# A change to a kernel

A Trainium2 kernel in Tile for eight cores. Each change is traced through the code before it is run; then its result is given, and at the end why.

## The inputs

From the reference program:

~~~python
D_MODEL = 1024
BATCH = 1
SEQ = 1024
DEPTH = 1
GDN_HEADS = 4
GDN_DK = 128
GDN_DV = 128
GDN_CONV = 4
GDN_CHUNK = 64
NSA_HEADS = 8
NSA_KV_HEADS = 2
NSA_DH = 64
CMP_BLOCK = 32
CMP_STRIDE = 16
CMP_HIDDEN = 256
SEL_BLOCK = 64
SEL_TOPK = 16
SEL_Q_BLOCK = 64
WINDOW = 512
WIN_Q_BLOCK = 128
FORCE_SCORE = 1e9
D_FF = 2816
FFN_CONV = 3
DN_ALPHA = (2 * DEPTH) ** 0.25
DN_BETA = (8 * DEPTH) ** -0.25
LN_EPS = 1e-5
RMS_EPS = 1e-6
GDN_QK = GDN_HEADS * GDN_DK
GDN_VW = GDN_HEADS * GDN_DV
NSA_QW = NSA_HEADS * NSA_DH
NSA_KVW = NSA_KV_HEADS * NSA_DH
IN_SIZES = (GDN_QK, GDN_QK, GDN_VW, GDN_VW, GDN_HEADS, GDN_HEADS,
            NSA_QW, NSA_KVW, NSA_KVW, NSA_KVW, NSA_KVW, NSA_KVW, NSA_KVW, 3 * NSA_HEADS,
            2 * D_MODEL)
D_IN = sum(IN_SIZES)
IN_SPLIT = [int(v) for v in np.cumsum(IN_SIZES)[:-1]]
kernel_name = "hybrid_gdn_nsa_convffn_deepnorm"
~~~

The reference program's inputs, by name, type and shape, before any split over the cores:

~~~text
x: bfloat16 [1, 1024, 1024]
w_in: bfloat16 [1, 1024, 5408]
gdn_conv_w: bfloat16 [1, 4, 1536]
gdn_a_log: bfloat16 [1, 4]
gdn_dt_bias: bfloat16 [1, 4]
gdn_norm_w: bfloat16 [1, 128]
cmp_pos_k: bfloat16 [1, 32, 64]
cmp_w1_k: bfloat16 [1, 2048, 256]
cmp_w2_k: bfloat16 [1, 256, 64]
cmp_pos_v: bfloat16 [1, 32, 64]
cmp_w1_v: bfloat16 [1, 2048, 256]
cmp_w2_v: bfloat16 [1, 256, 64]
w_branch_gdn: bfloat16 [1, 512, 1024]
w_branch_nsa: bfloat16 [1, 512, 1024]
w_out: bfloat16 [1, 1024, 1024]
ln1_g: bfloat16 [1, 1024]
ln1_b: bfloat16 [1, 1024]
w_up: bfloat16 [1, 1024, 5632]
ffn_conv_w: bfloat16 [1, 3, 5632]
w_down: bfloat16 [1, 2816, 1024]
ln2_g: bfloat16 [1, 1024]
ln2_b: bfloat16 [1, 1024]
~~~

## The kernel

This version passes the check below.

~~~python
import numpy as np
import ml_dtypes
import concourse.bass as bass
import concourse.tile as tile
from concourse import mybir
BF = mybir.dt.bfloat16
F32 = mybir.dt.float32
AF = mybir.ActivationFunctionType
ALU = mybir.AluOpType
AX = mybir.AxisListType
GROUPS = [list(range(8))]
NEG = -1e30
ALPHA = 2.0 ** 0.25
FG = [(0, 6), (6, 6), (12, 5), (17, 5)]
def input_shard_spec():
    return {}
def _consts():
    i = np.arange(128)
    P, C = i[:, None], i[None, :]
    ident = (P == C).astype(np.float32)
    half = (P // 64) == (C // 64)
    parts = {}
    parts["ident"] = ident
    parts["mcn"] = np.where(C > P, NEG, 0.0)
    parts["mct"] = np.where(C < P, NEG, 0.0)
    parts["mfn"] = np.where(C <= P, NEG, 0.0)
    parts["mft"] = np.where(P <= C, NEG, 0.0)
    q = np.arange(1024)
    n = np.arange(64)
    ok = (16 * n[None, :] + 31 <= q[:, None]) & (n[None, :] < 63)
    cn = np.where(ok, 0.0, NEG)
    parts["ccn"] = cn.reshape(8, 128, 64).transpose(1, 0, 2).reshape(128, 512)
    ct = np.full((128, 1024), NEG)
    ct[:64] = cn.T
    parts["cct"] = ct
    for lv in range(6):
        b = 1 << lv
        m = ((P // (2 * b)) == (C // (2 * b))) & ((C // b) % 2 == 1) & ((P // b) % 2 == 0) & half
        parts["lv%d" % lv] = m.astype(np.float32)
    parts["mean"] = np.full((128, 128), 1.0 / 1024)
    parts["rms"] = np.full((128, 2), 1.0 / 128)
    fl = np.ones((128, 16))
    fl[:, 0] = 0
    parts["flag"] = fl
    cb_off, cols, o = {}, [], 0
    for k, v in parts.items():
        cb_off[k] = (o, v.shape[1])
        cols.append(v)
        o += v.shape[1]
    cb = np.ascontiguousarray(np.concatenate(cols, 1)).astype(ml_dtypes.bfloat16)
    f = {}
    f["identf"] = ident
    f["cum"] = ((P <= C) & half).astype(np.float32)
    f["tot"] = half.astype(np.float32)
    f["p0"] = np.repeat((i < 64).astype(np.float32)[:, None], 128, 1)
    f["p1"] = np.repeat((i >= 64).astype(np.float32)[:, None], 128, 1)
    f["mq"] = np.where((P <= C) & half, 0.0, NEG)
    f["ma"] = np.where((P < C) & half, 0.0, NEG)
    f["hm"] = np.stack([(i < 64), (i >= 64)], 1).astype(np.float32)
    f["mhalf"] = np.full((128, 16), -0.5)
    cf_off, cols, o = {}, [], 0
    for k, v in f.items():
        cf_off[k] = (o, v.shape[1])
        cols.append(v)
        o += v.shape[1]
    cf = np.ascontiguousarray(np.concatenate(cols, 1)).astype(np.float32)
    return cb, cb_off, cf, cf_off
def kernel(tc, ins, outs, dbg=None):
    nc = tc.nc
    V, S, G, T = nc.vector, nc.scalar, nc.gpsimd, nc.tensor
    cb_np, cbo, cf_np, cfo = _consts()
    cb_d = nc.inline_tensor(cb_np)
    cf_d = nc.inline_tensor(cf_np)
    from contextlib import ExitStack
    st = ExitStack()
    with st:
        P = st.enter_context(tc.sbuf_pool(name="P", bufs=1))
        AR = st.enter_context(tc.sbuf_pool(name="AR", bufs=1))
        R = st.enter_context(tc.sbuf_pool(name="R", bufs=2))
        PA = st.enter_context(tc.psum_pool(name="PA", bufs=3))
        PN = st.enter_context(tc.psum_pool(name="PN", bufs=1))
        PB = st.enter_context(tc.psum_pool(name="PB", bufs=2))
        cur = [0]
        def arena(name, shape, dt, at=None):
            n = int(np.prod(shape[1:])) * (2 if dt == BF else 4)
            n = (n + 31) // 32 * 32
            if at is None:
                at = cur[0]
                cur[0] += n
            return AR.tile(shape, dt, name=name, offset=at)
        def pa(shape, dt=F32):
            return PA.tile(shape, dt, name="pa", tag="pa")
        def pn(shape, dt=F32):
            return PN.tile(shape, dt, name="pn", tag="pn")
        def pb(shape, dt=F32):
            return PB.tile(shape, dt, name="pb", tag="pb")
        pid_sp = nc.sync.partition_id()
        pid_v = nc.vector.partition_id()
        def col(off, size, mult, div=1):
            e = pid_sp if div == 1 else pid_sp // div
            return bass.ds(e * mult + off, size)
        NCB = cb_np.shape[1] - 128
        cb = P.tile([128, NCB], BF, name="cb")
        cf = P.tile([128, cf_np.shape[1]], F32, name="cf")
        idt = P.tile([128, 128], BF, name="idt")
        def CB(k):
            o, n = cbo[k]
            return cb[:, o - 128:o - 128 + n]
        def CF(k):
            o, n = cfo[k]
            return cf[:, o:o + n]
        ident = idt[:]
        wbr = arena("wbr", [128, 8, 1024], BF)
        wout = arena("wout", [128, 8, 1024], BF)
        gs_at = cur[0]
        gsrc = arena("gsrc", [128, 8, 3, 130], BF)
        gr_at = cur[0]
        grecv = arena("grecv", [128, 8, 3, 130], BF)
        og_at = cur[0]
        cur[0] += 2080
        or_at = cur[0]
        org = arena("org", [64, 8, 130], BF)
        cur[0] += 32
        va = arena("va", [128, 2, 8, 65], BF)
        gth = arena("gth", [128, 8, 3], F32)
        E0 = cur[0]
        wup = [None] * 4
        wt = arena("wt", [128, 8, 840], BF)
        wmix = arena("wmix", [128, 8, 256], BF)
        xT = arena("xT", [128, 8, 1026], BF)
        xs_at = cur[0]
        xs = arena("xs", [128, 8, 1024], BF)
        w1 = arena("w1", [128, 2, 16, 256], BF, at=xs_at)
        cur[0] = max(cur[0], E0 + 49152)
        E_end = cur[0]
        win = ins["w_in"]
        def ld(dst, src, eng=None):
            (eng or nc.sync).dma_start(out=dst, in_=src)
        def lw(c0, n, sl, dst=None):
            d = (wt if dst is None else dst)
            ld(d[:, :, c0:c0 + n], win[0, :, sl].rearrange("(k p) c -> p k c", p=128))
        xr = ins["x"][0].rearrange("(b p) d -> p b d", p=128)
        nc.scalar.dma_start(out=idt[:], in_=cb_d[:, 0:128])
        for i in range(4):
            ld(xs[:, 2 * i:2 * i + 2, :], xr[:, 2 * i:2 * i + 2, :], nc.scalar if i == 1 else nc.sync)
        lw(128, 128, col(512, 128, 128, 2))
        lw(0, 128, col(0, 128, 128, 2))
        lw(320, 64, col(1024, 64, 64))
        lw(256, 64, col(1536, 64, 64))
        cwq = P.tile([128, 4], BF, name="cwq")
        cwk = P.tile([128, 4], BF, name="cwk")
        cwv = P.tile([128, 4], BF, name="cwv")
        cw = ins["gdn_conv_w"]
        ld(cwq[:], cw[0, :, col(0, 128, 128, 2)].rearrange("j c -> c j"))
        ld(cwk[:], cw[0, :, col(512, 128, 128, 2)].rearrange("j c -> c j"))
        ld(cwv[64:128, :], cw[0, :, col(1024, 64, 64)].rearrange("j c -> c j"))
        lw(704, 64, col(2952, 64, 64, 4))
        lw(768, 64, col(3208, 64, 64, 4))
        lw(832, 1, col(2048, 1, 1, 2))
        lw(833, 1, col(2052, 1, 1, 2))
        lw(834, 3, col(3336, 3, 3))
        sc2 = P.tile([128, 2], BF, name="sc2")
        ld(sc2[:, 0:1], ins["gdn_a_log"][0:1, col(0, 1, 1, 2)].broadcast_to([128, 1]))
        ld(sc2[:, 1:2], ins["gdn_dt_bias"][0:1, col(0, 1, 1, 2)].broadcast_to([128, 1]))
        nw = P.tile([64, 1], BF, name="nw")
        ld(nw[:], ins["gdn_norm_w"][0:1, bass.ds((pid_sp % 2) * 64, 64)].rearrange("o c -> c o"))
        ld(cf[:], cf_d[:, :])
        lw(384, 64, col(2056, 64, 64))
        lw(448, 64, col(2824, 64, 64, 4))
        lw(512, 64, col(3080, 64, 64, 4))
        lw(576, 64, col(2568, 64, 64, 4))
        lw(640, 64, col(2696, 64, 64, 4))
        ld(cb[:], cb_d[:, 128:])
        lw(0, 128, col(3360, 128, 128), wmix)
        lw(128, 128, col(4384, 128, 128), wmix)
        w2 = P.tile([128, 2, 2, 128], BF, name="w2")
        G.memset(w2[:], 0.0)
        pe = P.tile([128, 2, 16], BF, name="pe")
        for i, sfx in enumerate("kv"):
            for par in range(2):
                ld(pe[par * 64:par * 64 + 64, i, :], ins["cmp_pos_" + sfx][0].rearrange("(l t) d -> t d l", t=2)[par])
            ld(w2[:, i, :, 0:64], ins["cmp_w2_" + sfx][0].rearrange("(k p) d -> p k d", p=128))
        def sl(n, o=0):
            return slice(o + n * 512, o + (n + 1) * 512)
        V.memset(xT[:, :, 0:2], 0.0)
        for b in range(8):
            p = pa([128, 8, 128], BF)
            for k in range(8):
                T.transpose(p[:, k, :], xs[:, b, k * 128:(k + 1) * 128], ident)
            dst = xT[:, :, 2 + b * 128:2 + (b + 1) * 128]
            if b % 2:
                S.copy(dst, p[:])
            else:
                V.tensor_copy(dst, p[:])
        for i, sfx in enumerate("kv"):
            ld(w1[:, i, :, :], ins["cmp_w1_" + sfx][0].rearrange("(l q) h -> q l h", q=128))
        frow = R.tile([66, 2, 128], BF, name="frow", tag="frow", bufs=1)
        ld(frow[:], ins["ffn_conv_w"][0].rearrange("j (t p) -> (j t) p", p=128).rearrange("(a q) p -> q a p", q=66))
        lrow = R.tile([8, 2, 128], BF, name="lrow", tag="lrow", bufs=1)
        ld(lrow[:, 0, :], ins["ln1_g"][0].rearrange("(t p) -> t p", p=128))
        ld(lrow[:, 1, :], ins["ln1_b"][0].rearrange("(t p) -> t p", p=128))
        for r in range(2):
            src = ins["w_branch_gdn" if r == 0 else "w_branch_nsa"][0].rearrange("(k p) c -> p k c", p=128)
            ld(wbr[:, r * 4:r * 4 + 4, :], src)
        ld(wout[:], ins["w_out"][0].rearrange("(k p) c -> p k c", p=128))
        wu = ins["w_up"][0].rearrange("(k p) c -> p k c", p=128)
        def ldup(g):
            t0, n = FG[g]
            for r in range(2):
                for h in range(2):
                    ld(wup[g][:, 4 * h:4 * h + 4, r, :],
                       wu[:, 4 * h:4 * h + 4, r * 2816 + t0 * 128:r * 2816 + (t0 + n) * 128])
        cwf = P.tile([128, 12], F32, name="cwf")
        V.memset(cwf[:], 0.0)
        V.tensor_copy(cwf[:, 0:4], cwq[:])
        V.tensor_copy(cwf[:, 4:8], cwk[:])
        V.tensor_copy(cwf[64:128, 8:12], cwv[64:128, :])
        nwf = P.tile([64, 1], F32, name="nwf")
        V.tensor_scalar(nwf[:], nw[:], 0.5, None, ALU.mult)
        scf = P.tile([128, 2], F32, name="scf")
        V.tensor_copy(scf[:], sc2[:])
        osg = arena("osg", [64, 8, 130], BF)
        G.memset(osg[:, 0, 0:2], 0.0)
        g1_at = cur[0]
        diag = arena("diag", [128, 12, 128], BF)
        for i in range(12):
            V.tensor_scalar(diag[:, i, :], ident, cwf[:, i:i + 1], None, ALU.mult)
        kp_at = cur[0]
        kpT = arena("kpT", [128, 1028], BF)
        qpT = arena("qpT", [128, 1028], BF)
        vp_at = cur[0]
        vpT = arena("vpT", [128, 1028], BF)
        V.memset(kpT[:, 0:3], 0.0)
        V.memset(qpT[:, 0:3], 0.0)
        G.memset(vpT[:], 0.0)
        G.memset(gsrc[:, 0, :, 0:2], 0.0)
        G.memset(gsrc[64:128, :, 2, :], 0.0)
        V.memset(va[:, :, :, 64:65], 1.0)
        N0 = E_end + 41408
        ncur = [N0]
        def arn(name, shape, dt):
            n = int(np.prod(shape[1:])) * (2 if dt == BF else 4)
            at = ncur[0]
            ncur[0] += (n + 31) // 32 * 32
            return AR.tile(shape, dt, name=name, offset=at)
        def two(eng_v, dst, src):
            if eng_v:
                V.tensor_copy(dst, src)
            else:
                S.copy(dst, src)
        def f4(shape):
            return R.tile(shape, F32, name="f4", tag="f4", bufs=4)
        def bc(t, n, m=8):
            return t.unsqueeze(2).broadcast_to([128, m, n])
        def bc4(a):
            return a.unsqueeze(1).broadcast_to([128, 4, 128])
        def proj(w, c0, evac, m=128):
            for n in range(2):
                p = pa([128, 512])
                for k in range(8):
                    T.matmul(p[0:m, :], w[:, k, c0:c0 + m], xT[:, k, 2 + n * 512:2 + (n + 1) * 512],
                             start=(k == 0), stop=(k == 7))
                evac(n, p)
        def projb(w, c0, evac, m=128):
            p = pb([128, 1024])
            for n in range(2):
                for k in range(8):
                    T.matmul(p[0:m, sl(n)], w[:, k, c0:c0 + m], xT[:, k, 2 + n * 512:2 + (n + 1) * 512],
                             start=(k == 0), stop=(k == 7))
                    if k % 2:
                        if k == 7:
                            evac(n, p[:, sl(n)])
                        yield 0.53
        def a2a(snd, rcv):
            with tc.collective(replica_groups=GROUPS, shared_outs=[rcv], sems=1) as cc:
                (r_,) = cc.sems
                cc.remote_dma_broadcast_einops(rcv, snd, remote_sem=r_, rearrange="R p S c -> S p R c")
                cc.wait_inc(r_, 16, acquire=[rcv])
        def exchange(src_rows, snd, rcv):
            p = pa([64, 8, 128], BF)
            for b in range(8):
                T.transpose(p[:, b, :], src_rows[:, b, :], ident)
            V.tensor_copy(snd[:, 0:4, 2:130], p[:, 0:4, :])
            S.copy(snd[:, 4:8, 2:130], p[:, 4:8, :])
            V.tensor_copy(snd[:, 1:8, 0:2], p[:, 0:7, 126:128])
            a2a(snd[:], rcv[:])
        ma_at = E_end + 67712
        def main():
            proj(wt, 128, lambda n, p: two(n, kpT[:, sl(n, 3)], p[:]))
            proj(wt, 0, lambda n, p: two(n, qpT[:, sl(n, 3)], p[:]))
            def ev_zv(n, p):
                S.copy(vpT[64:128, sl(n, 3)], p[64:128, :])
                th = f4([64, 512])
                S.activation(th[:], p[0:64, :], AF.Tanh, scale=0.5)
                V.scalar_tensor_tensor(th[:], th[:], 1.0, p[0:64, :], ALU.add, ALU.mult)
                G.tensor_scalar(gsrc[0:64, n * 4:n * 4 + 4, 2, 2:130],
                                th[:].rearrange("p (s c) -> p s c", s=4), nwf[:], None, ALU.mult)
            kq_at = cur[0]
            kqr = [arena("kqr%d" % i, [128, 8, 128], BF) for i in range(2)]
            ss = arena("ss", [128, 2, 8], F32)
            rn = arena("rn", [128, 2, 8], F32)
            def conv(i):
                src, d0, r = (kpT, 4, kqr[0]) if i == 0 else (qpT, 0, kqr[1])
                for hf in range(2):
                    hs = slice(4 * hf, 4 * hf + 4)
                    p = pa([128, 4, 128])
                    for b in range(4):
                        for j in range(4):
                            o = (hf * 4 + b) * 128 + j
                            T.matmul(p[:, b, :], src[:, o:o + 128], diag[:, d0 + j, :], start=(j == 0), stop=(j == 3))
                    th = f4([128, 4, 128])
                    S.activation(th[:], p[:], AF.Tanh, scale=0.5)
                    V.scalar_tensor_tensor(r[:, hs, :], th[:], 1.0, p[:], ALU.add, ALU.mult)
                    S.activation(th[:], r[:, hs, :], AF.Square)
                    V.tensor_reduce(ss[:, i, hs], th[:], AX.X, ALU.add)
                V.tensor_scalar(ss[:, i, :], ss[:, i, :], 4e-6, None, ALU.add)
                G.tensor_tensor(rn[:, i, :], ss[:, i, :], CF("mhalf")[:, 0:8], ALU.pow)
                if i:
                    V.tensor_scalar(rn[:, 1, :], rn[:, 1, :], 128.0 ** -0.5, None, ALU.mult)
            conv(0)
            sm = arena("sm", [128, 8, 5], F32)
            for b3 in range(0, 8, 3):
                nb = min(3, 8 - b3)
                p = pa([128, nb, 133])
                for b in range(nb):
                    bb = b3 + b
                    for k in range(8):
                        T.matmul(p[:, b, :], xT[:, k, 2 + bb * 128:2 + (bb + 1) * 128], wt[:, k, 704:837],
                                 start=(k == 0), stop=(k == 7))
                V.tensor_copy(sm[:, b3:b3 + nb, :], p[:, :, 128:133])
                S.copy(va[:, 0, b3:b3 + nb, 0:64], p[:, :, 0:64])
                S.copy(va[:, 1, b3:b3 + nb, 0:64], p[:, :, 64:128])
            conv(1)
            nea = P.tile([128, 1], F32, name="nea")
            S.activation(nea[:], scf[:, 0:1], AF.Exp)
            x2 = arena("x2", [128, 16], F32)
            V.tensor_scalar(x2[:, 0:8], sm[:, :, 1], scf[:, 1:2], None, ALU.add)
            V.tensor_scalar(x2[:, 8:16], sm[:, :, 0], -1.0, None, ALU.mult)
            ab = arena("ab", [128, 16], F32)
            V.tensor_scalar(ab[:], x2[:], -1.0, None, ALU.mult)
            V.tensor_tensor(ab[:], ab[:], x2[:], ALU.min)
            S.activation(ab[:], ab[:], AF.Exp)
            lnv = arena("lnv", [128, 16], F32)
            S.activation(lnv[:], ab[:], AF.Ln, bias=1.0)
            sp = arena("sp", [128, 16], F32)
            V.scalar_tensor_tensor(sp[:], x2[:], 0.0, lnv[:], ALU.max, ALU.add)
            gg = arena("gg", [128, 8], F32)
            V.tensor_scalar(gg[:], sp[:, 0:8], nea[:], -1.0, ALU.mult, ALU.mult)
            proj(wt, 256, ev_zv)
            pg = pa([128, 4, 8])
            for i, nm in enumerate(("cum", "tot", "p0", "p1")):
                T.matmul(pg[:, i, :], CF(nm), gg[:], start=True, stop=True)
            gq = arena("gq", [128, 6, 8], F32)
            V.tensor_copy(gq[:, 0:4, :], pg[:])
            V.tensor_scalar(gq[:, 4, :], sp[:, 8:16], -1.0, None, ALU.mult)
            V.tensor_tensor(gq[:, 5, :], gq[:, 0, :], gq[:, 4, :], ALU.add)
            V.tensor_tensor(gq[:, 1, :], gq[:, 1, :], gq[:, 0, :], ALU.subtract)
            ge = arena("ge", [128, 6, 8], F32)
            S.activation(ge[:], gq[:], AF.Exp)
            kdf = arena("kdf", [128, 8, 2], F32)
            V.tensor_tensor(kdf[:], ge[:, 1, :].unsqueeze(2).broadcast_to([128, 8, 2]),
                            CF("hm").unsqueeze(1).broadcast_to([128, 8, 2]), ALU.mult)
            vbf = arena("vbf", [128, 8], F32)
            V.tensor_scalar(vbf[:], ge[:, 4, :], 0.5, None, ALU.mult)
            S.activation(gth[:], sm[:, :, 2:5], AF.Tanh, scale=0.5)
            V.tensor_scalar(gth[:], gth[:], 0.5, 0.5, ALU.mult, ALU.add)
            kn = arena("kn", [128, 8, 128], BF)
            qn = arena("qn", [128, 8, 128], BF)
            kT_at = cur[0]
            kT = arena("kT", [128, 8, 2, 128], BF)
            kde = arena("kde", [128, 8, 2, 128], BF, at=kp_at)
            qd = arena("qd", [128, 8, 128], BF)
            kvb = arena("kvb", [128, 8, 192], BF)
            DT = []
            dt_at = cur[0]
            for i, (row, mk) in enumerate(((0, "mq"), (5, "ma"))):
                dst = (kn, qn)[i]
                V.tensor_tensor(dst[:], kqr[i][:], bc(rn[:, i, :], 128), ALU.mult)
                if i:
                    yield 1.0
                p = pa([128, 8, 128], BF)
                for b in range(8):
                    T.transpose(p[:, b, :], dst[:, b, :], ident)
                S.copy(kT[:, :, i, :], p[:])
                d = arena("dt%d" % i, [128, 8, 128], BF)
                for hf in range(2):
                    pr = pa([128, 4, 128])
                    e = f4([128, 4, 128])
                    for b in range(4):
                        bb = hf * 4 + b
                        T.transpose(pr[:, b, :], gq[:, row, bb:bb + 1].broadcast_to([128, 128]), CF("identf"))
                    for b in range(4):
                        bb = hf * 4 + b
                        V.scalar_tensor_tensor(e[:, b, :], pr[:, b, :], gq[:, 0, bb:bb + 1], CF(mk), ALU.subtract, ALU.add)
                    S.activation(d[:, hf * 4:hf * 4 + 4, :], e[:], AF.Exp)
                DT.append(d)
                yield 1.0
            pv = pa([128, 8, 64])
            for b in range(8):
                for j in range(4):
                    T.matmul(pv[:, b, :], vpT[:, b * 128 + j:b * 128 + j + 128], diag[:, 8 + j, 64:128],
                             start=(j == 0), stop=(j == 3))
            thv = f4([128, 8, 64])
            S.activation(thv[:], pv[:], AF.Tanh, scale=0.5)
            V.scalar_tensor_tensor(thv[:], thv[:], 1.0, pv[:], ALU.add, ALU.mult)
            AT = arena("AT", [128, 8, 128], BF)
            QT = arena("QT", [128, 8, 128], BF)
            for hf in range(4):
                p = pa([128, 2, 2, 128])
                for b in range(2):
                    bb = hf * 2 + b
                    T.matmul(p[:, b, :, :], kT[:, bb, 0, :], kT[:, bb, :, :], start=True, stop=True)
                hs = slice(hf * 2, hf * 2 + 2)
                V.tensor_tensor(AT[:, hs, :], p[:, :, 0, :], DT[1][:, hs, :], ALU.mult)
                V.tensor_tensor(QT[:, hs, :], p[:, :, 1, :], DT[0][:, hs, :], ALU.mult)
                yield 0.5
            for par in range(2):
                G.tensor_tensor(kde[:, :, par, :], kn[:], bc(kdf[:, :, par], 128), ALU.mult)
            G.tensor_tensor(qd[:], qn[:], bc(ge[:, 0, :], 128), ALU.mult)
            G.tensor_tensor(kvb[:, :, 128:192], thv[:], bc(vbf[:], 64), ALU.mult)
            V.tensor_tensor(kvb[:, :, 0:128], kn[:], bc(ge[:, 5, :], 128), ALU.mult)
            Tm = arena("Tm", [128, 8, 128], BF, at=kq_at)
            Um = arena("Um", [128, 8, 128], BF, at=kq_at + 2048)
            for lv in range(6):
                xbs = []
                for hf in range(2):
                    hs = slice(hf * 4, hf * 4 + 4)
                    mt = R.tile([128, 4, 128], BF, name="mt", tag="mt", bufs=3)
                    V.tensor_tensor(mt[:], AT[:, hs, :], bc4(CB("lv%d" % lv)), ALU.mult)
                    px = pa([128, 4, 128])
                    for b in range(4):
                        T.matmul(px[:, b, :], mt[:, b, :], ident if lv == 0 else Tm[:, hf * 4 + b, :],
                                 start=True, stop=True)
                    if lv == 0:
                        V.tensor_tensor(Um[:, hs, :], bc4(ident), mt[:], ALU.subtract)
                        V.tensor_tensor(Tm[:, hs, :], bc4(ident), px[:], ALU.subtract)
                    else:
                        xb = R.tile([128, 4, 128], BF, name="xb", tag="xb", bufs=3)
                        S.copy(xb[:], px[:])
                        xbs.append(xb)
                yield 0.6
                for hf, xb in enumerate(xbs):
                    hs = slice(hf * 4, hf * 4 + 4)
                    if lv < 5:
                        py = pa([128, 4, 128])
                        for b in range(4):
                            T.matmul(py[:, b, :], Um[:, hf * 4 + b, :], xb[:, b, :], start=True, stop=True)
                        V.tensor_tensor(Tm[:, hs, :], Tm[:, hs, :], py[:], ALU.subtract)
                    pz = pa([128, 4, 128])
                    for b in range(4):
                        T.matmul(pz[:, b, :], xb[:, b, :], Um[:, hf * 4 + b, :], start=True, stop=True)
                    V.tensor_tensor(Um[:, hs, :], Um[:, hs, :], pz[:], ALU.subtract)
                yield 0.8
            kcn = arena("kcn", [128, 8, 128], BF, at=dt_at)
            u0 = arena("u0", [128, 8, 64], BF, at=dt_at + 2048)
            PT = arena("PT", [128, 8, 2, 128], BF, at=kT_at)
            ET = arena("ET", [128, 8, 128], BF, at=g1_at)
            Sb = arena("Sb", [128, 16, 64], BF, at=vp_at)
            S32 = arena("S32", [128, 64], F32)
            ocg = arena("ocg", [128, 8, 64], BF)
            V.memset(Sb[:, 0, :], 0.0)
            def scan(n):
                b, par = n // 2, n % 2
                p = pa([128, 64])
                T.matmul(p[:], kde[:, b, par, :], u0[:, b, :], start=True, stop=(n == 0))
                if n == 0:
                    V.tensor_copy(Sb[:, 1, :], p[:])
                    V.tensor_copy(S32[:], p[:])
                else:
                    T.matmul(p[:], PT[:, b, par, :], Sb[:, n, :], start=False, stop=True)
                    V.scalar_tensor_tensor(Sb[:, n + 1, :], S32[:], ge[:, 2 + par, b:b + 1], p[:], ALU.mult, ALU.add)
                    V.scalar_tensor_tensor(S32[:], S32[:], ge[:, 2 + par, b:b + 1], p[:], ALU.mult, ALU.add)
            def prep1(j):
                p = pa([128, 2, 192])
                for b in range(2):
                    T.matmul(p[:, b, :], Um[:, j * 2 + b, :], kvb[:, j * 2 + b, :], start=True, stop=True)
                S.activation(kcn[:, 2 * j:2 * j + 2, :], p[:, :, 0:128], AF.Copy, scale=-1.0)
                S.copy(u0[:, 2 * j:2 * j + 2, :], p[:, :, 128:192])
            def prep2(j):
                p = pa([128, 2, 256])
                for b in range(2):
                    T.matmul(p[:, b, :], kcn[:, 2 * j + b, :], kde[:, 2 * j + b, :, :], start=True, stop=True)
                S.copy(PT[:, 2 * j:2 * j + 2, :, :], p[:].rearrange("p b (t c) -> p b t c", t=2))
                p = pa([128, 2, 128])
                for b in range(2):
                    bb = 2 * j + b
                    T.matmul(p[:, b, :], qd[:, bb, :], ident, start=True, stop=False)
                    T.matmul(p[:, b, :], kcn[:, bb, :], QT[:, bb, :], start=False, stop=True)
                S.copy(ET[:, 2 * j:2 * j + 2, :], p[:])
            def outp(j):
                po = pa([128, 2, 2, 64])
                for b in range(2):
                    bb = 2 * j + b
                    T.matmul(po[:, b, :, :], ET[:, bb, :], Sb[:, 2 * bb:2 * bb + 2, :], start=True, stop=False)
                    T.matmul(po[:, b, :, :], QT[:, bb, :], u0[:, bb, :].unsqueeze(1).broadcast_to([128, 2, 64]),
                             start=False, stop=True)
                S.copy(ocg[0:64, 2 * j:2 * j + 2, :], po[0:64, :, 0, :])
                S.copy(ocg[64:128, 2 * j:2 * j + 2, :], po[64:128, :, 1, :])
            prep1(0)
            yield 0.8
            prep2(0)
            yield 0.5
            for j in range(4):
                for n in range(4):
                    if 4 * j + n < 15:
                        scan(4 * j + n)
                    if j < 3 and n == 0:
                        prep1(j + 1)
                    if j < 3 and n == 2:
                        prep2(j + 1)
                    yield 0.5
                outp(j)
            yield 0.6
            exchange(ocg, osg, org)
            yield 5.0
            wup[2] = arena("wup2", [128, 8, 2, 640], BF, at=E_end)
            ldup(2)
            sq = arena("sq", [64, 8, 130], BF, at=gs_at + 4160)
            S.activation(sq[:], org[:], AF.Square)
            og = arena("og", [64, 8, 130], BF, at=og_at)
            V.tensor_tensor(og[:], org[:], grecv[0:64, :, 2, :], ALU.mult)
            pss = pa([128, 2, 4])
            for h in range(4):
                for c, lo, n in ((0, 2, 128), (1, 0, 2)):
                    for r in range(2):
                        T.matmul(pss[0:n, c, h:h + 1], sq[:, 2 * h + r, lo:lo + n], CB("rms")[0:64, 0:1],
                                 start=(r == 0), stop=(r == 1))
            rsr = P.tile([128, 2, 4], F32, name="rsr")
            G.memset(rsr[:], 1.0)
            V.tensor_scalar(rsr[:, 0, :], pss[:, 0, :], 1e-6, None, ALU.add)
            V.tensor_scalar(rsr[0:2, 1, :], pss[0:2, 1, :], 1e-6, None, ALU.add)
            G.tensor_tensor(rsr[:].rearrange("p a b -> p (a b)"), rsr[:].rearrange("p a b -> p (a b)"),
                            CF("mhalf")[:, 0:8], ALU.pow)
            oa = arena("oa", [128, 4, 130], BF, at=or_at)
            ogv = og[:].rearrange("p (h r) c -> p h r c", r=2)
            yield 3.0
            for hp in range(2):
                prs = pa([128, 2, 130])
                for h in range(2):
                    hh = 2 * hp + h
                    T.transpose(prs[:, h, 2:130], rsr[:, 0, hh:hh + 1].broadcast_to([128, 128]), CF("identf"))
                    T.transpose(prs[:, h, 0:2], rsr[0:2, 1, hh:hh + 1].broadcast_to([2, 128]), CF("identf")[0:2, 0:2])
                for r in range(2):
                    V.tensor_tensor(oa[r * 64:r * 64 + 64, 2 * hp:2 * hp + 2, :], prs[r * 64:r * 64 + 64, :, :],
                                    ogv[:, 2 * hp:2 * hp + 2, r, :], ALU.mult)
            yield 1.5
            ma = arena("ma", [128, 8, 130], BF, at=ma_at)
            held["ma"] = ma
            for m3 in range(0, 8, 3):
                nb = min(3, 8 - m3)
                p = pa([128, nb, 130])
                for m in range(nb):
                    for k in range(4):
                        T.matmul(p[:, m, :], wbr[:, k, (m3 + m) * 128:(m3 + m + 1) * 128], oa[:, k, :],
                                 start=(k == 0), stop=(k == 3))
                V.scalar_tensor_tensor(ma[:, m3:m3 + nb, :], grecv[:, m3:m3 + nb, 0, :], 1.0, p[:], ALU.add, ALU.mult)
                yield 1.0
        held = {}
        ocn = arn("ocn", [128, 8, 64], BF)
        def side():
            qm = arn("qm", [128, 1024], BF)
            qs = arn("qs", [128, 1024], BF)
            qw = arn("qw", [128, 1024], BF)
            qc = arn("qc", [128, 1024], BF)
            ksT = arn("ksT", [128, 1024], BF)
            kwT = arn("kwT", [128, 1024], BF)
            kst = arn("kst", [128, 2, 1056], BF)
            mxp = arn("mxp", [128, 24, 66], BF)
            G.memset(kst[:, :, 1016:1056], 0.0)
            G.memset(qm[64:65, :], 0.0)
            G.memset(ksT[64:65, :], 1.0)
            G.memset(kwT[64:65, :], 1.0)
            G.memset(mxp[:], 0.0)
            def ev_q(n, p):
                S.activation(qm[0:64, sl(n)], p[0:64, :], AF.Copy, scale=0.125)
                V.tensor_copy(ksT[0:64, sl(n)], p[64:128, :])
                for q_ in (qs, qw, qc):
                    V.tensor_copy(q_[0:64, sl(n)], qm[0:64, sl(n)])
            yield from projb(wt, 384, ev_q)
            def ev_w(n, p):
                S.copy(kwT[0:64, sl(n)], p[0:64, :])
                V.tensor_copy(kst[0:64, 0, sl(n)], p[64:128, :])
                if n == 0:
                    S.copy(kst[64:128, 0, 0:511], p[64:128, 1:512])
                else:
                    S.copy(kst[64:128, 0, 511:1023], p[64:128, :])
            yield from projb(wt, 512, ev_w)
            def ev_vc(n, p):
                V.tensor_copy(kst[0:64, 1, sl(n)], p[0:64, :])
                if n == 0:
                    S.copy(kst[64:128, 1, 0:511], p[0:64, 1:512])
                else:
                    S.copy(kst[64:128, 1, 511:1023], p[0:64, :])
            yield from projb(wt, 640, ev_vc, 64)
            def ev_mix(t):
                def f(n, p):
                    S.activation(gsrc[:, n * 4:n * 4 + 4, t, 2:130], p.rearrange("p (s c) -> p s c", s=4),
                                 AF.Tanh, scale=0.5)
                return f
            yield from projb(wmix, 0, ev_mix(0))
            yield from projb(wmix, 128, ev_mix(1))
            G.tensor_copy(gsrc[:, 1:8, :, 0:2], gsrc[:, 0:7, :, 128:130])
            V.tensor_copy(ax[:], xT[:, :, bass.ds(pid_v * 128, 130)])
            V.tensor_copy(flag[:], cb[:, bass.ds(pid_v + (cbo["flag"][0] - 128), 1)])
            a2a(gsrc[:].rearrange("p r t c -> p r (t c)"), grecv[:].rearrange("p r t c -> p r (t c)"))
            hid = arn("hid", [128, 2, 2, 64], BF)
            peb = arn("peb", [128, 4], F32)
            for i in range(2):
                p = pn([128, 2, 65])
                for m in range(2):
                    for l in range(16):
                        T.matmul(p[:, m, 64:65], w1[:, i, l, m * 128:(m + 1) * 128], pe[:, i, l:l + 1],
                                 start=(l == 0), stop=(l == 15))
                        if l % 8 == 7:
                            yield 0.4
                    for l in range(16):
                        T.matmul(p[:, m, 0:64], w1[:, i, l, m * 128:(m + 1) * 128],
                                 kst[:, i, 2 * l:2 * l + 1024].rearrange("p (n s) -> p n s", s=16)[:, :, 0],
                                 start=(l == 0), stop=(l == 15))
                        if l % 8 == 7 and not (m == 1 and l == 15):
                            yield 0.5
                V.tensor_copy(peb[:, 2 * i:2 * i + 2], p[:, :, 64])
                for m in range(2):
                    S.activation(hid[:, i, m, :], p[:, m, 0:64], AF.Gelu_apprx_tanh, bias=peb[:, i * 2 + m:i * 2 + m + 1])
            kca = arn("kca", [128, 128], BF)
            vca = arn("vca", [128, 65], BF)
            G.memset(kca[:], 0.0)
            G.memset(kca[64:65, :], 1.0)
            G.memset(vca[:], 0.0)
            G.memset(vca[:, 64:65], 1.0)
            wup[0] = arena("wup0", [128, 8, 2, 768], BF, at=E0)
            wup[1] = arena("wup1", [128, 8, 2, 768], BF, at=E0 + 24576)
            for g in range(2):
                ldup(g)
            def att_max(b, br):
                bs = slice(b * 128, (b + 1) * 128)
                k0 = 0 if br == 0 else max(0, b - 4)
                nt = b + 1 - k0
                kT_ = ksT if br == 0 else kwT
                far = br == 1 and b >= 4
                ps = pb([128, 1024])
                w = nt * 128
                for c in range(0, w, 512):
                    ce = min(w, c + 512)
                    has_d = c <= w - 128 < ce
                    has_f = far and c == 0
                    T.matmul(ps[:, c:ce], qm[0:65, bs], kT_[0:65, k0 * 128 + c:k0 * 128 + ce],
                             start=True, stop=not (has_d or has_f))
                    if has_f:
                        T.matmul(ps[:, 0:128], ident, CB("mfn"), start=False, stop=not has_d)
                    if has_d:
                        T.matmul(ps[:, w - 128:w], ident, CB("mcn"), start=False, stop=True)
                ix = b * 2 + br
                V.tensor_reduce(mxp[:, ix, 64:65], ps[:, 0:w], AX.X, ALU.max, negate=True)
                return 0.1 + w / 1900.0
            for b in range(3):
                for br in range(2):
                    yield att_max(b, br)
            p = pn([128, 64])
            for m in range(2):
                T.matmul(p[:], w2[:, 0, m, :], hid[:, 0, m, :], start=(m == 0), stop=(m == 1))
            V.tensor_copy(kca[0:64, 0:64], p[0:64, :])
            p = pn([64, 64])
            for m in range(2):
                T.matmul(p[:], hid[:, 1, m, :], w2[:, 1, m, 0:64], start=(m == 0), stop=(m == 1))
            V.tensor_copy(vca[0:64, 0:64], p[:])
            for br in range(2):
                yield att_max(3, br)
            pc = pn([128, 8, 64])
            for b in range(8):
                T.matmul(pc[:, b, :], qm[0:65, b * 128:(b + 1) * 128], kca[0:65, 0:64], start=True, stop=True)
            sct = arn("sct", [128, 8, 64], F32)
            V.tensor_tensor(sct[:], pc[:], CB("ccn").rearrange("p (b n) -> p b n", b=8), ALU.add)
            mxc = arn("mxc", [128, 8], F32)
            V.tensor_reduce(mxc[:], sct[:], AX.X, ALU.max, negate=True)
            V.tensor_scalar(mxp[:, 16:24, 64], mxc[:], 1e20, None, ALU.min)
            yield 0.5
            for br in range(2):
                yield att_max(4, br)
            def rows(h):
                ptr = pn([65, 2, 4, 128], BF)
                for br, qa in enumerate((qs, qw)):
                    for b in range(4):
                        T.transpose(ptr[:, br, b, :], mxp[:, (4 * h + b) * 2 + br, 0:65], ident)
                    V.tensor_copy(qa[64:65, sl(h)], ptr[64:65, br, :, :].rearrange("p b c -> p (b c)"))
            rows(0)
            yield 0.4
            for br in range(2):
                yield att_max(5, br)
            pt = pn([65, 8, 128], BF)
            for b in range(8):
                T.transpose(pt[:, b, :], mxp[:, 16 + b, 0:65], ident)
            V.tensor_copy(qc[64:65, :], pt[64:65, :, :].rearrange("p b c -> p (b c)"))
            yield 0.4
            for b in (6, 7):
                for br in range(2):
                    yield att_max(b, br)
            pcT = arn("pcT", [128, 1024], BF)
            pp = pb([128, 1024])
            for n in range(2):
                T.matmul(pp[:, sl(n)], kca[0:65, :], qc[0:65, sl(n)], start=True, stop=False)
                T.matmul(pp[:, sl(n)], ident, CB("cct")[:, sl(n)], start=False, stop=True)
                if n:
                    S.activation(pcT[:], pp[:], AF.Exp)
                yield 0.5
            def att_exp(b, br):
                bs = slice(b * 128, (b + 1) * 128)
                k0 = 0 if br == 0 else max(0, b - 4)
                nt = b + 1 - k0
                kT_, qa = (ksT, qs) if br == 0 else (kwT, qw)
                far = br == 1 and b >= 4
                w = nt * 128
                ps = pb([128, 1024])
                for t in range(nt):
                    kt = k0 + t
                    msk = "mct" if kt == b else ("mft" if (far and t == 0) else None)
                    ts_ = slice(t * 128, (t + 1) * 128)
                    T.matmul(ps[:, ts_], kT_[0:65, kt * 128:(kt + 1) * 128], qa[0:65, bs],
                             start=True, stop=msk is None)
                    if msk:
                        T.matmul(ps[:, ts_], ident, CB(msk), start=False, stop=True)
                if br == 0:
                    pT = R.tile([128, 1024], BF, name="pT", tag="pT", bufs=3)
                else:
                    pT = R.tile([128, 640], BF, name="pW", tag="pW", bufs=3)
                S.activation(pT[:, 0:w], ps[:, 0:w], AF.Exp)
                return (pT, k0, nt), 0.1 + w / 1700.0
            def att_out(g, pTs):
                po = pn([128, 2, 3, 65])
                for i in range(2):
                    b = 2 * g + i
                    T.matmul(po[:, i, 0, :], pcT[:, b * 128:(b + 1) * 128], vca[:], start=True, stop=True)
                    for br in range(2):
                        pT, k0, nt = pTs[2 * i + br]
                        for t in range(nt):
                            T.matmul(po[:, i, 1 + br, :], pT[:, t * 128:(t + 1) * 128], va[:, br, k0 + t, :],
                                     start=(t == 0), stop=(t == nt - 1))
                rc = R.tile([128, 2, 3], F32, name="rc", tag="rc", bufs=2)
                V.tensor_scalar(rc[:], po[:, :, :, 64], 1e-30, None, ALU.max)
                V.reciprocal(rc[:], rc[:])
                V.tensor_tensor(rc[:], rc[:], gth[:, 2 * g:2 * g + 2, :], ALU.mult)
                ot = R.tile([128, 2, 3, 64], F32, name="ot", tag="ot", bufs=1)
                V.tensor_tensor(ot[:], po[:, :, :, 0:64], rc[:].unsqueeze(3).broadcast_to([128, 2, 3, 64]), ALU.mult)
                V.tensor_tensor(ot[:, :, 0, :], ot[:, :, 0, :], ot[:, :, 1, :], ALU.add)
                V.tensor_tensor(ocn[:, 2 * g:2 * g + 2, :], ot[:, :, 0, :], ot[:, :, 2, :], ALU.add)
            prev = None
            for g in range(4):
                cur_ = []
                for i in range(2):
                    for br in range(2):
                        if g == 2 and i == 0 and br == 0:
                            rows(1)
                        r_, t_ = att_exp(2 * g + i, br)
                        cur_.append(r_)
                        if prev is not None and i == 0 and br == 0:
                            att_out(g - 1, prev)
                        yield t_
                prev = cur_
            att_out(3, prev)
        ax = P.tile([128, 8, 130], BF, name="ax")
        flag = P.tile([128, 1], F32, name="flag")
        with tc.manual_schedule(engines={mybir.EngineType.PE}):
            side_it = side()
            def fill(t):
                while t > 0:
                    try:
                        t -= next(side_it)
                    except StopIteration:
                        return
            for t in main():
                fill(t)
            for _ in side_it:
                pass
        osn = arena("osn", [64, 8, 130], BF)
        assert cur[0] <= N0, cur[0] - E_end
        assert ncur[0] <= ma_at, ncur[0] - E_end
        G.memset(osn[:, 0, 0:2], 0.0)
        orn = arena("orn", [64, 8, 130], BF, at=gs_at + 2080)
        exchange(ocn, osn, orn)
        wup[3] = arena("wup3", [128, 8, 2, 640], BF, at=E_end + 20480)
        ldup(3)
        lx = E_end + 40960
        cur[0] = lx
        class QP:
            def tile(self, shape, dt, name):
                return arena(name, shape, dt)
        Q = QP()
        ma = held["ma"]
        ob = arena("ob", [128, 4, 130], BF, at=or_at + 1056)
        orv = orn[:].rearrange("p (h r) c -> p h r c", r=2)
        for r in range(2):
            two(r, ob[r * 64:r * 64 + 64, :, :], orv[:, :, r, :])
        mxt = [Q.tile([128, 3, 130], BF, name="mxt%d" % i) for i in range(2)]
        cur[0] = max(cur[0], lx + 12288)
        mx = Q.tile([128, 8, 130], BF, name="mx")
        for i, m3 in enumerate((0, 3, 6)):
            nb = min(3, 8 - m3)
            p = pa([128, nb, 130])
            for m in range(nb):
                for k in range(4):
                    T.matmul(p[:, m, :], wbr[:, 4 + k, (m3 + m) * 128:(m3 + m + 1) * 128], ob[:, k, :],
                             start=(k == 0), stop=(k == 3))
            t = mxt[i % 2]
            V.scalar_tensor_tensor(t[:, 0:nb, :], grecv[:, m3:m3 + nb, 1, :], 1.0, p[:], ALU.add, ALU.mult)
            V.tensor_tensor(mx[:, m3:m3 + nb, :], t[:, 0:nb, :], ma[:, m3:m3 + nb, :], ALU.add)
        rr = Q.tile([128, 8, 130], F32, name="rr")
        rb = Q.tile([128, 2, 8, 130], BF, name="rb")
        pm = PB.tile([128, 2, 512], F32, name="pm", tag="pb")
        for m in range(8):
            ms = slice(m * 128, (m + 1) * 128)
            p = pa([128, 130])
            for k in range(8):
                T.matmul(p[:], wout[:, k, ms], mx[:, k, :], start=(k == 0), stop=(k == 7))
            V.scalar_tensor_tensor(rr[:, m, :], p[:], 0.5 / ALPHA, ax[:, m, :], ALU.mult, ALU.add)
            S.copy(rb[:, 0, m, :], rr[:, m, :])
            S.activation(rb[:, 1, m, :], rr[:, m, :], AF.Square)
        for s_ in range(2):
            for k in range(8):
                T.matmul(pm[:, s_, 0:130], CB("mean"), rb[:, s_, k, :], start=(k == 0), stop=(k == 7))
        mu = Q.tile([128, 130], F32, name="mu")
        sd = Q.tile([128, 130], F32, name="sd")
        V.tensor_copy(mu[:], pm[:, 0, 0:130])
        V.tensor_tensor(sd[:], mu[:], mu[:], ALU.mult)
        V.tensor_tensor(sd[:], pm[:, 1, 0:130], sd[:], ALU.subtract)
        V.tensor_scalar(sd[:], sd[:], 0.0, 1e-5 / ALPHA ** 2, ALU.max, ALU.add)
        S.activation(sd[:], sd[:], AF.Sqrt)
        hT = Q.tile([128, 8, 130], BF, name="hT")
        for q in range(2):
            V.tensor_tensor(rr[:, 4 * q:4 * q + 4, :], rr[:, 4 * q:4 * q + 4, :],
                            mu[:].unsqueeze(1).broadcast_to([128, 4, 130]), ALU.subtract)
        V.reciprocal(sd[:], sd[:])
        wdn2 = arena("wdn2", [128, 6, 1024], BF, at=lx)
        wdn = arena("wdn", [128, 16, 1024], BF, at=0)
        wd = ins["w_down"][0].rearrange("(k p) c -> p k c", p=128)
        for c in range(0, 16, 4):
            ld(wdn[:, c:c + 4, :], wd[:, c:c + 4, :])
        for c in (0, 3):
            ld(wdn2[:, c:c + 3, :], wd[:, 16 + c:19 + c, :])
        fcwf = P.tile([128, 132], F32, name="fcwf")
        p = pa([128, 2, 66], BF)
        for a in range(2):
            T.transpose(p[:, a, :], frow[:, a, :], ident[0:66, 0:66])
        V.tensor_copy(fcwf[:], p[:].rearrange("p a q -> p (a q)"))
        for j in range(3):
            V.tensor_scalar(fcwf[:, j * 44 + 22:j * 44 + 44], fcwf[:, j * 44 + 22:j * 44 + 44], 0.5 / ALPHA, None, ALU.mult)
        lnf = P.tile([128, 2, 8], F32, name="lnf")
        p = pa([128, 2, 8], BF)
        for a in range(2):
            T.transpose(p[:, a, :], lrow[:, a, :], ident[0:8, 0:8])
        V.tensor_copy(lnf[:], p[:])
        for q in range(2):
            V.tensor_tensor(rr[:, 4 * q:4 * q + 4, :], rr[:, 4 * q:4 * q + 4, :],
                            sd[:].unsqueeze(1).broadcast_to([128, 4, 130]), ALU.mult)
            for k in range(4 * q, 4 * q + 4):
                if k % 2:
                    S.activation(hT[:, k, :], rr[:, k, :], AF.Identity, scale=lnf[:, 0, k:k + 1], bias=lnf[:, 1, k:k + 1])
                else:
                    V.tensor_scalar(hT[:, k, :], rr[:, k, :], lnf[:, 0, k:k + 1], lnf[:, 1, k:k + 1], ALU.mult, ALU.add)
            V.tensor_scalar(hT[:, 4 * q:4 * q + 4, 0:2], hT[:, 4 * q:4 * q + 4, 0:2], flag[:], None, ALU.mult)
        y = PB.tile([128, 1024], F32, name="y", tag="pb")
        gT = arena("gT", [128, 22, 128], BF, at=gr_at)
        cvs = [arena("cv%d" % i, [128, 128], F32, at=gs_at + 512 * i) for i in range(6)]
        ths = [arena("fth%d" % i, [128, 128], F32, at=gs_at + 512 * (6 + i)) for i in range(3)]
        ci = 0
        def down(k):
            for hlf in range(2):
                hs = slice(hlf * 512, hlf * 512 + 512)
                T.matmul(y[:, hs], gT[:, k, :], wdn[:, k, hs] if k < 16 else wdn2[:, k - 16, hs],
                         start=(k == 0), stop=(k == 21))
                if k == 0:
                    for m in range(4 * hlf, 4 * hlf + 4):
                        T.matmul(y[:, m * 128:(m + 1) * 128], hT[:, m, 2:130], ident, start=False, stop=False)
        for g in range(4):
            t0, n = FG[g]
            for t in range(n):
                cv = []
                for r in range(2):
                    p = pa([128, 130])
                    for k in range(8):
                        T.matmul(p[:], wup[g][:, k, r, t * 128:(t + 1) * 128], hT[:, k, :], start=(k == 0), stop=(k == 7))
                    f = r * 22 + t0 + t
                    c = cvs[ci % 6]
                    ci += 1
                    S.activation(c[:], p[:, 0:128], AF.Copy, scale=fcwf[:, f:f + 1])
                    V.scalar_tensor_tensor(c[:], p[:, 1:129], fcwf[:, 44 + f:45 + f], c[:], ALU.mult, ALU.add)
                    V.scalar_tensor_tensor(c[:], p[:, 2:130], fcwf[:, 88 + f:89 + f], c[:], ALU.mult, ALU.add)
                    cv.append(c)
                th = ths[(t0 + t) % 3]
                S.activation(th[:], cv[0][:], AF.Tanh, scale=0.5)
                V.scalar_tensor_tensor(th[:], th[:], 1.0, cv[0][:], ALU.add, ALU.mult)
                G.tensor_tensor(gT[:, t0 + t, :], th[:], cv[1][:], ALU.mult)
                if t0 + t >= 2:
                    down(t0 + t - 2)
        down(20)
        down(21)
        cur[0] = E0
        ln2 = Q.tile([128, 2, 1024], BF, name="ln2")
        ld(ln2[:, 0, :], ins["ln2_g"][0:1, :].broadcast_to([128, 1024]))
        ld(ln2[:, 1, :], ins["ln2_b"][0:1, :].broadcast_to([128, 1024]))
        yn = Q.tile([128, 1024], BF, name="yn")
        bst = Q.tile([128, 2, 6], F32, name="bst")
        for i in range(2):
            V.bn_stats(bst[:, i, :], y[:, i * 512:(i + 1) * 512])
        mv = Q.tile([128, 2], F32, name="mv")
        V.bn_aggr(mv[:], bst[:])
        V.tensor_scalar(mv[:, 1:2], mv[:, 1:2], 1e-5 / ALPHA ** 2, None, ALU.add)
        rsd = Q.tile([128, 2], F32, name="rsd")
        G.tensor_tensor(rsd[:, 0:1], mv[:, 1:2], CF("mhalf")[:, 0:1], ALU.pow)
        V.scalar_tensor_tensor(rsd[:, 1:2], mv[:, 0:1], -1.0, rsd[:, 0:1], ALU.mult, ALU.mult)
        fo = Q.tile([128, 2, 512], BF, name="fo")
        fall = arena("fall", [128, 2, 8, 512], BF, at=E0 + 24576)
        outr = outs[0][0].rearrange("(r p) (h d) -> p h r d", p=128, h=2)
        for hlf in range(2):
            hs = slice(hlf * 512, hlf * 512 + 512)
            if hlf == 0:
                V.tensor_scalar(yn[:, hs], y[:, hs], mv[:, 0:1], rsd[:, 0:1], ALU.subtract, ALU.mult)
            else:
                S.activation(yn[:, hs], y[:, hs], AF.Identity, scale=rsd[:, 0:1], bias=rsd[:, 1:2])
            V.tensor_tensor(yn[:, hs], yn[:, hs], ln2[:, 0, hs], ALU.mult)
            V.tensor_tensor(fo[:, hlf, :], yn[:, hs], ln2[:, 1, hs], ALU.add)
            with tc.collective(replica_groups=GROUPS, shared_outs=[fall[:, hlf, :, :]], sems=1) as cc:
                (r3,) = cc.sems
                cc.remote_dma_broadcast_einops(fall[:, hlf, :, :], fo[:, hlf, :], remote_sem=r3, repeat="R p c -> S p R c")
                cc.wait_inc(r3, 16, acquire=[fall[:, hlf, :, :]])
            nc.sync.dma_start(out=outr[:, hlf, :, :], in_=fall[:, hlf, :, :])
~~~

## The check

Each version is built for the chip and then run in the instruction-level simulator with its race detector on. The run must end, and the outputs must be finite and agree with the reference within bounds. A version can fail by a data race, a semaphore race, a deadlock, NaN or inf, wrong values, a read of memory that it has not written, or a refusal by the build. The simulator fills memory that was never written with NaN and refuses most reads of bytes that still belong to an earlier tile. Tile gives a tile its slot at its first write; tiles of one tag take their slots in the order in which the code first writes them, while other ready work may be reordered; a deadlock over slots is found when the kernel is built.

## Change 1, to the kernel above

~~~diff
--- before.py
+++ after.py
@@ -3,6 +3,8 @@
 import concourse.bass as bass
 import concourse.tile as tile
 from concourse import mybir
+from concourse.libnrt import PhysicalAddress
+from concourse.replica_groups import get_dma_mask_from_physical, logical_to_physical_core_id
 BF = mybir.dt.bfloat16
 F32 = mybir.dt.float32
 AF = mybir.ActivationFunctionType
@@ -918,8 +920,18 @@
                 S.activation(yn[:, hs], y[:, hs], AF.Identity, scale=rsd[:, 0:1], bias=rsd[:, 1:2])
             V.tensor_tensor(yn[:, hs], yn[:, hs], ln2[:, 0, hs], ALU.mult)
             V.tensor_tensor(fo[:, hlf, :], yn[:, hs], ln2[:, 1, hs], ALU.add)
-            with tc.collective(replica_groups=GROUPS, shared_outs=[fall[:, hlf, :, :]], sems=1) as cc:
-                (r3,) = cc.sems
-                cc.remote_dma_broadcast_einops(fall[:, hlf, :, :], fo[:, hlf, :], remote_sem=r3, repeat="R p c -> S p R c")
-                cc.wait_inc(r3, 16, acquire=[fall[:, hlf, :, :]])
-            nc.sync.dma_start(out=outr[:, hlf, :, :], in_=fall[:, hlf, :, :])
+        halves = [fall[:, h, :, :] for h in range(2)]
+        with tc.collective(replica_groups=GROUPS, shared_outs=halves, sems=2) as cc:
+            for arm in tc.SwitchCoreId([mybir.EngineType.Pool]):
+                me = arm.logical % 8
+                core = [logical_to_physical_core_id(arm.logical - me + r, arm.node_id_4, trn_type="TRN2") for r in range(8)]
+                root = PhysicalAddress.from_phys(core[0], node_id=arm.node_id_4)
+                masks = [get_dma_mask_from_physical(c, core[0]) for c in core]
+                for h in range(2):
+                    cc.remote_dma(fall[:, h, me, :], fo[:, h, :], remote_sem=cc.sems[h], pid=root.pnc,
+                                  routing_id=root.rid, dma_engine_mask=masks[me])
+                if me == 0:
+                    for h in range(2):
+                        cc.wait_inc(cc.sems[h], sum(bin(m).count("1") for m in masks), acquire=[halves[h]])
+        for h in range(2):
+            nc.sync.dma_start(out=outr[:, h, :, :], in_=fall[:, h, :, :])
~~~

### Trace

1. Hunks in order.
   - Hunk one adds the imports `PhysicalAddress`, `get_dma_mask_from_physical` and `logical_to_physical_core_id`. It touches no memory.
   - Hunk two removes the collective inside the `hlf` loop, with its single semaphore `r3`, its broadcast to all ranks, its `cc.wait_inc(r3, 16, ...)` and the store of that half.
   - It adds one collective after the loop with `shared_outs=halves, sems=2`, and a switch over core ids on Pool. Each core makes two point-to-point sends to `core[0]`. The wait sits under `if me == 0:`. Two stores on the sync queue follow.
   - Buffers touched: `fo` ([128,2,512] BF), `fall` ([128,2,8,512] BF at `E0 + 24576`) and the DRAM output. No PSUM and no pool tag changes.

2. Operands of the send. The source `fo[:, h, :]` is [128,512]. The destination `fall[:, h, me, :]` is also [128,512]. Both are bf16 in SBUF, so nothing is cast and partitions come from dim 0. For me=0, h=0 the free offset is 0. For me=3, h=1 it is (1*8+3)*512 = 5632 elements. For me=7, h=1 it is 7680, ending at 8192, which is exactly the end of the tile's row. The sixteen destination slices are disjoint, so no two senders write the same bytes on core 0.

3. Is `fo` complete when the sends start? `V.tensor_tensor(fo[:, hlf, :], ...)` is written for hlf=0 and hlf=1 before the `with`. The sends name `fo` as their source, so the dependency on the two vector writes is traced. Nothing writes `fo` afterwards. This closes without a finding.

4. Place of `fall`. It holds 2*8*512*2 = 16384 bytes per partition, from E0+24576 to E0+40960. `wup1` was put at `E0 + 24576` with 8*2*768*2 = 24576 bytes, so `fall` lies wholly inside the old `wup1`. Those bytes hold up-projection weights until a write into `fall` replaces them. `ln2`, `yn`, `bst`, `mv`, `rsd` and `fo` begin at E0 and take about 4096+2048+64+32+32+2048 bytes. They end far below E0+24576, so they do not overlap.

5. Can a remote write reach core 0 while core 0 still reads `wup1`? The last read of `wup[1]` is in group g=1 of the FFN loop, well before `y` is complete. The destination is named in `shared_outs=halves`, the form that the old block used for the same region. The handshake behind it is not printed. On the printed lines the receiver's region is declared to the collective before the sends, and no unguarded path shows.

6. Semaphore counts on core 0. `cc.sems[0]` is raised only by the h=0 sends and `cc.sems[1]` only by the h=1 sends, so one half cannot fill the other's count. The threshold is `sum(bin(m).count("1") for m in masks)`. Each sender uses `masks[me]`, so if every selected engine posts one increment the total matches the sum. The old wait was 16 for eight senders, which would be two engines each. The mask helper's body is not printed, so the number itself cannot be formed, but the two sides use the same masks. All eight senders contribute, core 0 included, because the send is outside the `if`. No reachable wait is left short on the printed lines.

7. The waits that went with the removed block. Formerly every core ran `cc.wait_inc(r3, 16, acquire=[fall[:, hlf, :, :]])`, and every core was a destination of the broadcast. Now, what writes `fall` on core 1? For arm.logical=1, me=1, the destination is `root.pnc`, and `root` is built from `core[0]`. Core 1's send therefore goes to core 0. Arms 2 to 7 do the same, each using `core[0]`. No line sends to core 1, and no compute instruction or DMA on core 1 writes its own `fall`. The local slot `fall[:, h, 1, :]` is not filled either.

8. Is the read of `fall` limited to core 0? The store is `for h in range(2): nc.sync.dma_start(out=outr[:, h, :, :], in_=fall[:, h, :, :])`. It stands outside the `with`, outside the switch and outside `if me == 0:`. All eight cores issue it. On core 4, h=0 reads 128 x 8 x 512 elements from E0+24576 to E0+32768, and h=1 reads on to E0+40960. By step 4 those are bytes last written by `ldup(1)` into `wup1`, and by step 7 no write into `fall` happened there. This is a read of bytes that still belong to an earlier tile, on seven of eight cores and on every schedule.

9. Does the declaration in `shared_outs` fill the bytes? It tells the scheduler that the collective writes the region, so the build may accept the store as a read of a written tile. It moves no data. The acquire that would hand the region over is also emitted only for me=0. How the simulator marks ownership of shared outputs on a core that receives nothing is not in the printed lines. If the declaration clears ownership, the store copies weights, or NaN, into the output of cores 1 to 7.

10. Remaining places. Could cores 1 to 7 hang? They have no wait on `cc.sems`, so no count is unmet. Core 0's DMA after its wait is ordered by the acquire. Could the wait inside only one arm be refused by the builder? The builder's rule for `SwitchCoreId` is not printed, and the Trainium skill does not say. On core 0 the store itself is sound: in the Trainium skill's DMA page, "DMA: Bandwidth & Descriptors", the data has landed only when the full completion count has arrived, and both halves wait for the full sum.

11. Weighing. The sends, offsets and counts for core 0 hold together, and core 0's output would be right. The fault is on cores 1 to 7: their unconditional store reads `fall`, which nothing writes there, over bytes left by `wup1`. It is certain on every schedule and comes before any comparison of values. A pass remains possible only if core 0's output alone counts and the shared-output declaration silences the ownership check. The forecast is a refused read of another tile's data, with wrong values on the other cores as the next form.

Verdict before the run: it reads memory that it has not written, or goes out of bounds (chance of passing: 35 in 100).

### Result

The version read memory that it had not written, or went out of bounds.

~~~text
concourse.bass_interp.WorkerFailure: Worker process crashed during simulation: 2 (exit code 1), 4 (exit code 1), 8 (exit code 1)
Worker 2 raised RuntimeError: Attempt to read data for sbuf tensor fall_2773 (id: 187) accessed memory that's potentially conflicting with
- wup1_1368 (line 92, id: 121)
(The other workers' errors are in this exception's `raised`, and on stderr.)
~~~

## Trying a fix

Steps 7 and 8 found it: the message's worker 2 reads `fall` over bytes still held by `wup1`, which step 4 places at the same `E0 + 24576`. The repair must confine both stores to the core that receives; sending to every core would undo the gather.

~~~diff
--- before.py
+++ after.py
@@ -934,4 +934,6 @@
                     for h in range(2):
                         cc.wait_inc(cc.sems[h], sum(bin(m).count("1") for m in masks), acquire=[halves[h]])
-        for h in range(2):
-            nc.sync.dma_start(out=outr[:, h, :, :], in_=fall[:, h, :, :])
+        for arm in tc.SwitchCoreId([mybir.EngineType.SP]):
+            if arm.logical % 8 == 0:
+                for h in range(2):
+                    nc.sync.dma_start(out=outr[:, h, :, :], in_=fall[:, h, :, :])
~~~

Only core 0 now reads `fall`, after the join of the Pool switch, so each store waits for the full count of its half. Cores 1 to 7 read nothing unwritten. New risks are a second switch on the sync engine with empty arms, and a check that compares the output of every core, since seven of them now store nothing. A fault in the sends could also have been hidden. The last two weigh most. Chance of passing: 62 in 100.

The patched version passed the check.

The run confirms that confining both stores to core 0 cures the fault, and that the check accepts it; the patched version was not run on a chip. It keeps the gather, and on core 0 each store still waits for the count of its half. It gives up the output on cores 1 to 7, which the kernel before the change stored on every core. The stores could instead go under `if me == 0:` in the Pool switch, issued from the Pool queue; no run tested that.

## Why change 1 failed

The rule that decides comes from the message and the code: in the simulator, for most reads, a core may read only bytes of an on-chip buffer that its own instructions or a delivery have last written through that same buffer, not through an earlier tile on those bytes. Before the change the broadcast filled `fall` on every core, and each core's store waited for its own count, so the unconditional store was safe.

The `wait_inc` under `me == 0` does not hold the other cores back: a count announced in one arm is padded up in the others at the join. On a chip cores 1 to 7 would store leftover weights; whether anyone reads those outputs is not printed (not run).

The trace in hindsight. Steps 7 and 8 decided it.

Step 7's "every core ran `cc.wait_inc`" is false: it only declares a count that later accesses of the acquired buffer wait for. Step 10's "They have no wait on `cc.sems`" is false: a store after the join waits for the largest count, which the join pads up on cores 1 to 7, so no hang follows.

Step 9 left ownership open; the message settles it: naming `fall` in `shared_outs` did not release `wup1`'s bytes. The pass of the patched version shows that the sends to core 0 and their counts serve, and that this check accepts stores from core 0 only. Step 6's mask total and step 5's handshake rested on unprinted bodies.

To carry over. When an all-receive exchange becomes a gather to one core, check that every later read of the receive buffer is limited to that core or finds bytes that something else wrote into the buffer, and look at which earlier tile lies under the buffer on the others.
